# A change to a kernel

A Trainium2 kernel in Tile for eight cores. Each change is traced through the code before it is run; then its result is given, and at the end why.

## The inputs

From the reference program:

~~~python
D_MODEL = 1024
BATCH = 1
SEQ = 512
DEPTH = 1
CHUNK = 64
MIX_A_WIDTH = D_MODEL // 2
MIX_B_WIDTH = D_MODEL - MIX_A_WIDTH
A_GROUPS = 8
A_GROUP_DIM = MIX_A_WIDTH // A_GROUPS
A_BLOCK = 128
B_HEADS = 8
B_HEAD_DIM = MIX_B_WIDTH // B_HEADS
B_LEFT_CHUNKS = 8
B_BAND = (B_LEFT_CHUNKS + 1) * CHUNK
REL_CLIP = 128
PEER_HEADS = 8
PEER_NKEYS = 128
PEER_EXPERTS = PEER_NKEYS * PEER_NKEYS
PEER_QDIM = 256
PEER_HALF = PEER_QDIM // 2
PEER_TOPK = 16
PEER_TOKEN_BLOCK = 128
IN_COLS = 2 * MIX_A_WIDTH + 3 * MIX_B_WIDTH
EPS = 1e-6
NEG_INF = -1e30
kernel_name = "hybrid_gmlp_chunkattn_peer_block"
_drawn_inputs = setup_float32
def setup_float32(seed: int = 0) -> dict:
    key = jax.random.key(0)
    ks = jax.random.split(key, 16)
    f32 = jnp.float32
    nrm = lambda k, shape, sc: jax.random.normal(k, shape, f32) * sc
    return {
        "x": nrm(ks[0], (BATCH, SEQ, D_MODEL), 1.0),
        "ln_mix_g": 1.0 + nrm(ks[1], (DEPTH, D_MODEL), 0.02),
        "w_in": nrm(ks[2], (DEPTH, D_MODEL, IN_COLS), D_MODEL ** -0.5),
        "gmlp_norm_g": 1.0 + nrm(ks[3], (DEPTH, MIX_A_WIDTH), 0.02),
        "gmlp_w_s": nrm(ks[4], (DEPTH, A_GROUPS, A_BLOCK, A_BLOCK), A_BLOCK ** -0.5),
        "gmlp_b_s": 1.0 + nrm(ks[5], (DEPTH, A_GROUPS, A_BLOCK), 0.1),
        "q_norm_g": 1.0 + nrm(ks[6], (DEPTH, B_HEAD_DIM), 0.02),
        "k_norm_g": 1.0 + nrm(ks[7], (DEPTH, B_HEAD_DIM), 0.02),
        "rel_bias": nrm(ks[8], (DEPTH, B_HEADS, 2 * REL_CLIP + 1), 0.1),
        "w_out": nrm(ks[9], (DEPTH, D_MODEL, D_MODEL), D_MODEL ** -0.5),
        "ln_ffn_g": 1.0 + nrm(ks[10], (DEPTH, D_MODEL), 0.02),
        "peer_w_query": nrm(ks[11], (DEPTH, D_MODEL, PEER_HEADS * PEER_QDIM), D_MODEL ** -0.5),
        "peer_sub_keys": nrm(ks[12], (DEPTH, PEER_HEADS, 2, PEER_NKEYS, PEER_HALF), PEER_HALF ** -0.5),
        "peer_u": nrm(ks[13], (DEPTH, PEER_EXPERTS, D_MODEL), D_MODEL ** -0.5),
        "peer_v": nrm(ks[14], (DEPTH, PEER_EXPERTS, D_MODEL), 0.1),
    }
def setup_float32(seed=0):
    import zlib
    import numpy as np
    out = dict(_drawn_inputs(seed))
    spreads = {}
    factors = {'ln_mix_g': 3.742,
     'gmlp_norm_g': 23.152,
     'q_norm_g': 8.0,
     'k_norm_g': 8.0,
     'rel_bias': 23.138,
     'ln_ffn_g': 64.0,
     'gmlp_b_s': 3.573}
    for name, (base, spread) in spreads.items():
        noise = np.random.default_rng([zlib.crc32(name.encode()), seed]).standard_normal(out[name].shape)
        drawn = base * np.exp(spread * noise) if base else spread * noise
        out[name] = __import__('jax').numpy.asarray(drawn.astype(out[name].dtype))
    for name, factor in factors.items():
        out[name] = (out[name] * factor).astype(out[name].dtype)
    return out
def setup_inputs():
    return {k: jnp.asarray(v).astype(jnp.bfloat16) for k, v in setup_float32(0).items()}
~~~

## The kernel

This version passes the check below. Parts that the changes do not touch are left out, as marked.

~~~python
import collections
import contextlib
import concourse.bass as bass
from concourse import mybir
F32 = mybir.dt.float32
BF = mybir.dt.bfloat16
FR = mybir.dt.float32r
FH = mybir.dt.float16
U32 = mybir.dt.uint32
I32 = mybir.dt.int32
AF = mybir.ActivationFunctionType
ALU = mybir.AluOpType
AX = mybir.AxisListType
ET = mybir.EngineType
GROUPS = [list(range(8))]
EPS = 1e-6
NT = 6
NEG = -1e30
STARTS = [0, 16, 24, 29, 33, 36, 38, 40] + list(range(42, 50))
COUNTS = [16, 8, 5, 4, 3, 2, 2, 2]
def input_shard_spec():
    c = ("core_a", "core_b", "hbm")
# ... lines 23 to 31 left out
    }
def kernel(tc, ins, outs):
    with tc.manual_schedule(engines={ET.PE, ET.Activation, ET.DVE, ET.SP}):
        _body(tc, ins, outs)
def _body(tc, ins, outs):
    nc = tc.nc
    V, S, P, T, Y = nc.vector, nc.scalar, nc.gpsimd, nc.tensor, nc.sync
    def exchange(out, in_, stream, behind=(), **kw):
        block = nc.cur_bb.bb.instructions
        n = len(block)
        with tc.collective(replica_groups=GROUPS, shared_outs=[out], sems=1, stream=stream) as cc:
            (sem,) = cc.sems
            inc = cc.remote_dma_broadcast_einops(out, in_, remote_sem=sem, **kw)
            cc.wait_inc(sem, inc, acquire=[out])
        for first in behind:
            after(first, next(i for i in block[n:] if i.engine == ET.Pool), "ahead of the exchange on its engine")
        return block[-1]
    def inst(i):
        return i if isinstance(i, mybir.Instruction) else i.ins
    def after(first, then, reason):
        tc.add_manual_dep(inst(then), inst(first).name, mybir.DependencyInfo(mybir.DependencyClass.Sync, mybir.DependencyReason.DATA), reason=reason)
    with contextlib.ExitStack() as st:
        sb = st.enter_context(tc.tile_pool(name="sb", bufs=1))
        tk = st.enter_context(tc.tile_pool(name="tk", bufs=1))
        ps = st.enter_context(tc.tile_pool(name="ps", bufs=1, space=bass.MemoryType.PSUM))
        dr = st.enter_context(tc.tile_pool(name="dr", bufs=1, space=bass.MemoryType.DRAM))
        def psA(shape, dt, name):
            return ps.tile(shape, dt, name=name, tag="A", bufs=2)
        def psB(shape, dt, name):
            return ps.tile(shape, dt, name=name, tag="B", bufs=2)
        def psC(shape, dt, name):
            return ps.tile(shape, dt, name=name, tag="C", bufs=2)
        def psU(shape, dt, name):
            return ps.tile(shape, dt, name=name, tag="U", bufs=2)
        early = contextlib.ExitStack()
        er = early.enter_context(tc.tile_pool(name="early", bufs=1))
        first = contextlib.ExitStack()
        fr = first.enter_context(tc.tile_pool(name="first", bufs=1, side="right"))
        fill = collections.deque()
        def F(engines):
            for e in engines:
                if fill:
                    fill.popleft()(e)
        pid = S.partition_id()
        idb = sb.tile([128, 128], BF, name="idb")
        P.memset(idb[:], 1.0)
        P.affine_select(out=idb[:], in_=idb[:], pattern=[[-1, 128]], compare_op=ALU.is_equal, fill=0.0, base=0, channel_multiplier=1)
        vecs = sb.tile([32, 128], BF, name="vecs")
        V.memset(vecs[:], 0.0)
        Y.dma_start(out=vecs[0:8, :], in_=ins["ln_mix_g"][0].rearrange("(k p) -> k p", p=128))
        x = [er.tile([128, 1024], BF, name="xin", tag="big", bufs=8) for _ in range(4)]
        def load_x(a):
            Y.dma_start(out=x[a][:], in_=ins["x"][0][128 * a:128 * a + 128, :])
        win = fr.tile([128, 8, 5, 64], BF, name="win")
        def load_w(eng, index, j):
            eng.dma_start(
                out=win[:, :, j, :],
                in_=ins["w_in"][0][:, bass.ds(index * 64 + 512 * j, 64)].rearrange("(k p) c -> p k c", p=128),
            )
        for j in range(3):
            load_w(S, pid, j)
        rb = er.tile([1, 257], BF, name="rb")
        Y.dma_start(out=rb[:], in_=ins["rel_bias"][0])
        load_x(0)
        load_x(1)
        dum = sb.tile([1, 8], F32, name="dum")
        V.memset(dum[:], 0.0)
        S.activation(out=dum[:, 0:1], in_=dum[:, 1:2], func=AF.Gelu_apprx_tanh)
        pidy = Y.partition_id()
        load_w(Y, pidy, 3)
# ... lines 102 to 104 left out
        wsr = er.tile([128, 128], BF, name="wsr")
        Y.dma_start(out=wsr[:], in_=ins["gmlp_w_s"][0, 0])
        sk = er.tile([128, 2, 128], BF, name="sk")
        gvb = er.tile([128, 64], BF, name="gvb")
        Y.dma_start(out=gvb[:], in_=ins["gmlp_norm_g"][0].partition_broadcast(128))
        UT = sb.tile([128, 16, 8, 128], BF, name="UT")
        for i in range(NT):
            Y.dma_start_transpose(out=UT[:, i], in_=ins["peer_u"][0][128 * i:128 * i + 128, :])
        Y.dma_start(out=sk[:], in_=ins["peer_sub_keys"][0, 0].rearrange("h k d -> k h d"))
        P.dma_start(out=vecs[17:18, 0:64], in_=ins["q_norm_g"][0:1, :])
        P.dma_start(out=vecs[18:19, 0:64], in_=ins["k_norm_g"][0:1, :])
        P.dma_start(out=vecs[8:16, :], in_=ins["ln_ffn_g"][0].rearrange("(k p) -> k p", p=128))
        P.dma_start(out=vecs[16:17, :], in_=ins["gmlp_b_s"][0])
        idf = sb.tile([128, 128], F32, name="idf")
        P.tensor_copy(idf[:], idb[:])
        ones = sb.tile([32, 128], F32, name="ones")
        V.memset(ones[:], 1.0)
        onesb = sb.tile([128, 1], BF, name="onesb")
        V.memset(onesb[:], 1.0)
        pw = sb.tile([128, 8], F32, name="pw")
        V.memset(pw[:], -0.5)
        idz = sb.tile([32, 64], BF, name="idz")
        V.memset(idz[:], 0.0)
        V.tensor_copy(idz[:, 0:32], idb[0:32, 0:32])
        cst = sb.tile([128, 2, 16], BF, name="cst")
        for j in range(16):
            V.memset(cst[:, 0, j:j + 1], float(STARTS[j]))
            V.memset(cst[:, 1, j:j + 1], float(STARTS[j] - (STARTS[j - 1] if j else 0)))
        erow = er.tile([1, 640], BF, name="erow")
        V.memset(erow[:, 639:640], 0.0)
        warm = psA([128, 8, 128], BF, "warm")
        def dummy(n):
            for i in range(n):
                T.transpose(warm[:, i % 8, :], idb[:], idb[:])
        dummy(10)
        def warmup(n):
            w = psU([128, 8, 128], BF, "u_p")
            for i in range(n):
                T.transpose(w[:, i % 8, :], idb[:], idb[:])
        gcol = sb.tile([128, 32], F32, name="gcol")
        gcol_p = psC([128, 8], BF, "gcol_p")
        T.transpose(gcol_p[:], vecs[0:8, :], idb[0:8, 0:8])
        V.tensor_copy(gcol[:, 0:8], gcol_p[:])
        def rsqrt_mean(out, ss, n):
            V.tensor_scalar(out=out, in0=ss, scalar1=1.0 / n, scalar2=EPS, op0=ALU.mult, op1=ALU.add)
            return P.tensor_tensor(out=out, in0=out, in1=pw[0:out.shape[0], 0:out.free_size()], op=ALU.pow)
        wp = fr.tile([128, 8, 5, 64], FR, name="wp")
        for j in range(5):
            P.tensor_copy(wp[:, :, j, :], win[:, :, j, :])
        ssx = er.tile([128, 4], F32, name="ssx")
        rx = er.tile([128, 4], F32, name="rx")
        junk = er.tile([128, 1024], BF, name="junk")
        uvg = er.tile([128, 4, 2, 64], F32, name="uvg")
        qkv = er.tile([128, 4, 3, 64], F32, name="qkv")
        va = er.tile([128, 4, 64], BF, name="va")
        ssv = [er.tile([128, 2], F32, name=f"ssv{h}") for h in range(2)]
        ssvr = [er.tile([128, 8, 2], F32, name=f"ssvr{h}") for h in range(2)]
        xT = [fr.tile([128, 8, 256], FR, name=f"xT{h}") for h in range(2)]
# ... lines 163 to 180 left out
        def proj_act(a):
            h, j = a // 2, a % 2
            S.activation(out=uvg[:, a, :, :].rearrange("p j c -> p (j c)"), in_=pps[a][:, 0:128], func=AF.Gelu_apprx_tanh, scale=rx[:, a:a + 1])
            S.activation(out=junk[:, 0:64], in_=uvg[:, a, 1, :], func=AF.Square, accum_out=ssv[h][:, j:j + 1])
        def proj_dve(a):
            V.tensor_scalar(out=qkv[:, a, :, :].rearrange("p j c -> p (j c)"), in0=pps[a][:, 128:320], scalar1=rx[:, a:a + 1], scalar2=None, op0=ALU.mult)
# ... lines 187 to 189 left out
        escr = dr.tile([1, 640], BF, name="escr")
        P.dma_start(out=escr[:], in_=erow[:])
        biasr = er.tile([128, 512], BF, name="biasr")
        eap = escr[:]
        bias_in = P.dma_start(out=biasr[:], in_=bass.AP(eap.tensor, eap.offset, [[1, 128], [1, 512]]))
        gqk = er.tile([64, 1], F32, name="gqk")
        gm1 = er.tile([128, 1], F32, name="gm1")
        gm2 = er.tile([1, 1], F32, name="gm2")
        wT = er.tile([128, 128], FR, name="wT")
        kyT = er.tile([128, 2, 128], FR, name="kyT")
        gmax = sb.tile([128, 1], F32, name="gmax")
        gsc = er.tile([128, 8], F32, name="gsc")
        ginv = er.tile([128, 1], F32, name="ginv")
# ... lines 203 to 217 left out
        def consts_d():
            sk_p = psC([128, 2, 128], BF, "sk_p")
            T.transpose(sk_p[:, 0, :], sk[:, 0, :], idb[:])
            T.transpose(sk_p[:, 1, :], sk[:, 1, :], idb[:])
            V.tensor_copy(kyT[:], sk_p[:])
        def consts_c():
            gmx_p = psC([128, 1], F32, "gmx_p")
            T.matmul(gmx_p[:], lhsT=ones[0:1, :], rhs=gm2[:], start=True, stop=True)
            V.tensor_scalar(out=gmax[:], in0=gmx_p[:], scalar1=1e-30, scalar2=None, op0=ALU.max)
            V.reciprocal(ginv[:], gmax[:])
            V.tensor_scalar(out=gsc[:], in0=gcol[:, 8:16], scalar1=ginv[:], scalar2=None, op0=ALU.mult)
        xo = []
        for h in range(2):
            xh = er.tile([32, 1024], BF, name=f"xo{h}")
            for j in range(2):
                Y.dma_start(out=xh[16 * j:16 * j + 16, :], in_=ins["x"][0][bass.ds(pidy * 16 + 128 * (2 * h + j), 16), :])
            xo.append(xh)
        wo = er.tile([128, 8, 1024], BF, name="wo")
        wq = er.tile([128, 8, 256], BF, name="wq")
        def load_wo(pieces, then=None):
            for i, hf in pieces:
                d = Y.dma_start(
                    out=wo[64 * hf:64 * hf + 64, 4 * i:4 * i + 4, :],
                    in_=ins["w_out"][0][512 * hf + 256 * i:512 * hf + 256 * i + 256, :].rearrange("(r p) d -> p r d", p=64),
                )
                if then is not None:
                    after(then, d, "the exchange goes first")
        def load_wq(then):
            d = Y.dma_start(out=wq[:], in_=ins["peer_w_query"][0].rearrange("(k p) c -> p k c", p=128))
            after(then, d, "the exchange goes first")
        U = []
        def load_u(n, then):
            for _ in range(n):
                i = NT + len(U)
                ui = er.tile([128, 1024], BF, name="ui", tag="big", bufs=8)
                d = Y.dma_start(out=ui[:], in_=ins["peer_u"][0][128 * i:128 * i + 128, :])
                after(then, d, "the exchange goes first")
                U.append(ui)
        def ut(i):
            def f(eng):
                u_p = psU([128, 8, 128], BF, "u_p")
                for k in range(8):
                    T.transpose(u_p[:, k, :], U[i - NT][:, 128 * k:128 * k + 128], idb[:])
                if eng == "v":
                    V.tensor_copy(UT[:, i], u_p[:])
                else:
                    S.activation(out=UT[:, i], in_=u_p[:], func=AF.Copy)
            return f
        for i in range(NT, 16):
            fill.append(ut(i))
        kT = er.tile([64, 512], FR, name="kT")
        rq, kn, qT, qkps = {}, {}, {}, {}
        pows = []
        def norm_a(h):
            t0, t1 = 2 * h, 2 * h + 2
            sq = er.tile([128, 2, 2, 64], F32, name="sq", bufs=2)
            V.tensor_tensor(out=sq[:], in0=qkv[:, t0:t1, 0:2, :], in1=qkv[:, t0:t1, 0:2, :], op=ALU.mult)
            r = er.tile([128, 4], F32, name="rqk", bufs=2)
            V.tensor_reduce(out=r[:], in_=sq[:].rearrange("p a j c -> p (a j) c"), axis=AX.X, op=ALU.add)
            pows.append(rsqrt_mean(r[:], r[:], 64.0))
            rq[h] = r[:].rearrange("p (a j) -> p a j", j=2)
            V.tensor_copy(va[:, t0:t1], qkv[:, t0:t1, 2, :])
            qk_p = psB([64, 2, 256], F32, "qk_p")
            for j in range(2):
                T.transpose(qk_p[:, 0, 128 * j:128 * j + 128], qkv[:, t0 + j, 0, :], idf[:])
            qkps[h] = qk_p
        def norm_b(h):
            t0, t1 = 2 * h, 2 * h + 2
            kn[h] = kk = er.tile([128, 2, 64], F32, name="kn", bufs=2)
            V.tensor_tensor(out=kk[:], in0=qkv[:, t0:t1, 1, :], in1=rq[h][:, :, 1].unsqueeze(2).to_broadcast([128, 2, 64]), op=ALU.mult)
        def norm_c(h):
# ... lines 289 to 291 left out
            q = er.tile([64, 256], FR, name="qT", bufs=2)
# ... lines 293 to 295 left out
        mix = [er.tile([128, 2, 128], F32, name=f"mix{h}") for h in range(2)]
        sps, prs, dens = {}, {}, {}
        def att_s(a):
            h, j = a // 2, a % 2
            n = 128 * (a + 1)
            s_p = psA([128, 512], F32, "s_p")
            T.matmul(s_p[:, 0:n], lhsT=qT[h][:, 128 * j:128 * j + 128], rhs=kT[:, 0:n], start=True, stop=True)
            sps[a] = s_p
        def att_max(a):
            h, j = a // 2, a % 2
            n = 128 * (a + 1)
            ss = er.tile([128, 512], F32, name="ss", bufs=2)
            V.scalar_tensor_tensor(out=ss[:, 0:n], in0=sps[a][:, 0:n], scalar=rq[h][:, j, 0:1], in1=bias[:, 512 - n:512], op0=ALU.mult, op1=ALU.add)
            nmx = er.tile([128, 1], F32, name="nmx", bufs=2)
            den = er.tile([128, 1], F32, name="den", bufs=2)
            V.tensor_reduce(out=nmx[:], in_=ss[:, 0:n], axis=AX.X, op=ALU.max, negate=True)
            pr = er.tile([128, 512], BF, name="pr", bufs=2)
            S.activation(out=pr[:, 0:n], in_=ss[:, 0:n], func=AF.Exp, bias=nmx[:], accum_out=den[:])
            prs[a], dens[a] = pr, den
        def att_t(a):
            pT_p = psB([128, 4, 128], BF, "pT_p")
            for i in range(a + 1):
                T.transpose(pT_p[:, i, :], prs[a][:, 128 * i:128 * i + 128], idb[:])
            pT = er.tile([128, 4, 128], BF, name="pT", bufs=2)
            V.tensor_copy(pT[:, 0:a + 1, :], pT_p[:, 0:a + 1, :])
            rden = er.tile([128, 1], F32, name="rden", bufs=2)
            V.reciprocal(rden[:], dens[a][:])
            prs[a], dens[a] = pT, rden
        def att_o(a):
            h, j = a // 2, a % 2
            o_p = psC([128, 64], F32, "o_p")
            for i in range(a + 1):
                T.matmul(o_p[:], lhsT=prs[a][:, i, :], rhs=va[:, i, :], start=(i == 0), stop=(i == a))
            V.tensor_scalar(out=mix[h][:, j, 64:128], in0=o_p[:], scalar1=dens[a][:], scalar2=None, op0=ALU.mult)
        rvs, vns = {}, {}
        def gate_a(h):
            rv = er.tile([128, 2], F32, name="rv", bufs=2)
            V.tensor_reduce(out=rv[:], in_=ssvr[h][:].rearrange("p r f -> p f r"), axis=AX.X, op=ALU.add)
            rsqrt_mean(rv[:], rv[:], 512.0)
            rvs[h] = rv
        def gate_b(h):
            t0, t1 = 2 * h, 2 * h + 2
            vn = er.tile([128, 2, 64], FR, name="vn", bufs=2)
            for j in range(2):
                V.scalar_tensor_tensor(out=vn[:, j, :], in0=uvg[:, t0 + j, 1, :], scalar=rvs[h][:, j:j + 1], in1=gvb[:], op0=ALU.mult, op1=ALU.mult)
            sp_p = psC([128, 2, 64], F32, "sp_p")
            T.matmul(sp_p[:].rearrange("p a c -> p (a c)"), lhsT=wT[:], rhs=vn[:].rearrange("p a c -> p (a c)"), start=True, stop=True)
            V.scalar_tensor_tensor(out=mix[h][:, :, 0:64], in0=sp_p[:], scalar=gcol[:, 16:17], in1=uvg[:, t0:t1, 0, :], op0=ALU.add, op1=ALU.mult)
        mR = {}
        mixdone = []
        got_m = []
        def mix_t(h):
            m_p = psB([128, 2, 128], F32, "m_p")
            for j in range(2):
                T.transpose(m_p[:, j, :], mix[h][:, j, :], idf[:])
            mT = er.tile([128, 8, 2, 2, 16], BF, name=f"mT{h}")
            m_v = m_p[:].rearrange("p a (s t) -> p s a t", t=16)
            V.tensor_copy(mT[:, :, 0], m_v)
            mixdone.append(V.tensor_tensor(out=mT[:, :, 1], in0=m_v, in1=mT[:, :, 0], op=ALU.subtract))
            m = er.tile([128, 8, 64], BF, name=f"mR{h}")
            got_m.append(exchange(m[:], mT[:].rearrange("p s h a t -> p s (h a t)"), "m", rearrange="R p S f -> S p R f", behind=(bias_in, pows[0])))
            mR[h] = m
        got = []
        x1ps = {}
        x1T, xa, xgs, r1s, sqs = {}, {}, {}, {}, {}
        def x1_a(h):
            x1_p = psC([128, 8, 2, 32], F32, "x1_p")
            for r in range(-1, 8):
                for k in range(8):
                    o = x1_p[:, k, :, :].rearrange("p h t -> p (h t)")
                    if r < 0:
                        T.matmul(o, lhsT=xo[h][:, 128 * k:128 * k + 128], rhs=idz[:], start=(k == 0), stop=False)
                    else:
                        m = T.matmul(o, lhsT=wo[:, r, 128 * k:128 * k + 128], rhs=mR[h][:, r, :], start=False, stop=(r == 7 and k == 7))
                    if r == 0 and k == 0:
                        got.append(m)
            x1ps[h] = x1_p
        def x1_e(h):
            x1_p = x1ps[h]
            xl = er.tile([128, 8, 32], F32, name="xl", bufs=2)
            S.activation(out=xl[:], in_=x1_p[:, :, 1, :], func=AF.Copy)
            x1 = sb.tile([128, 8, 32], FR, name=f"x1T{h}")
            V.tensor_tensor(out=x1[:], in0=x1_p[:, :, 0, :], in1=xl[:], op=ALU.add)
            x1T[h] = x1
            sqx = er.tile([128, 8, 32], BF, name="sqx", bufs=2)
            S.activation(out=sqx[:], in_=x1[:].bitcast(F32), func=AF.Square)
            xg = er.tile([128, 8, 32], F32, name="xg", bufs=2)
            V.tensor_tensor(out=xg[:], in0=x1[:].bitcast(F32), in1=gsc[:].unsqueeze(2).to_broadcast([128, 8, 32]), op=ALU.mult)
            xgs[h], sqs[h] = xg, sqx
        def x1_b(h):
            ssx_p = psC([32, 1], F32, "ssx_p")
            for k in range(8):
                T.matmul(ssx_p[:], lhsT=sqs[h][:, k, :], rhs=onesb[:], start=(k == 0), stop=(k == 7))
            r1 = er.tile([32, 1], F32, name="r1", bufs=2)
            rsqrt_mean(r1[:], ssx_p[:], 1024.0)
            r1s[h] = r1
        def x1_c(h):
            dg = er.tile([32, 32], F32, name="dg", bufs=2)
            V.tensor_scalar(out=dg[:], in0=idf[0:32, 0:32], scalar1=r1s[h][:], scalar2=None, op0=ALU.mult)
            r1_p = psC([128, 32], F32, "r1_p")
            T.matmul(r1_p[:], lhsT=ones[:], rhs=dg[:], start=True, stop=True)
            xb = er.tile([128, 8, 32], FH, name=f"xb{h}")
            V.tensor_tensor(out=xb[:], in0=xgs[h][:], in1=r1_p[:].unsqueeze(1).to_broadcast([128, 8, 32]), op=ALU.mult)
            xah = sb.tile([128, 8, 8, 32], FH, name=f"xa{h}")
            exchange(xah[:].rearrange("p r k t -> p r (k t)"), xb[:].rearrange("p k t -> p (k t)"), "x", repeat="R p f -> S p R f", behind=(bias_in, pows[0]))
            xa[h] = xah
        sc = {}
        qlast = []
        def query(h):
            qq_p = psA([128, 2, 256], F32, "qq_p")
            for hf in range(2):
                for k in range(8):
                    m = T.matmul(qq_p[:, hf, :], lhsT=wq[:, k, 128 * hf:128 * hf + 128], rhs=xa[h][:, :, k, :].rearrange("p r (a t) -> p a r t", a=2), start=(k == 0), stop=(k == 7))
            got.append(m)
            qq = er.tile([128, 2, 256], FR, name="qq", bufs=2)
            V.tensor_scalar(out=qq[:], in0=qq_p[:], scalar1=gmax[:], scalar2=None, op0=ALU.mult)
            return qq
        def scores(h, qq):
            sch = sb.tile([128, 2, 2, 128], F32, name=f"sc{h}")
            sc_p = psC([128, 2, 2, 128], F32, "sc_p")
            for j in range(2):
                for hf in range(2):
                    m = T.matmul(sc_p[:, j, hf, :], lhsT=qq[:, hf, 128 * j:128 * j + 128], rhs=kyT[:, hf, :], start=True, stop=True)
            S.activation(out=sch[:], in_=sc_p[:], func=AF.Copy)
            sc[h] = sch
            qlast.append(m)
        hT = [sb.tile([128, 16, 2, 128], BF, name=f"hT{h}") for h in range(2)]
        H = collections.deque()
# ... lines 424 to 437 left out
        def G(n=1):
            for _ in range(min(n, len(H))):
                h, i, f = H.popleft()
                while fill and 16 - len(fill) <= i:
                    F("s")
                f()
        tks, sls = {}, {}
        def topk_a(h):
            v16 = tk.tile([128, 2, 2, 16], F32, name="v16", bufs=2)
            ix = tk.tile([128, 2, 16, 2], U32, name="ix", bufs=2)
            rows = [(a, hf) for a in range(2) for hf in range(2)]
            tmps = {}
            for step in range(5):
                for a, hf in rows:
                    row = sc[h][:, a, hf, :]
                    if step == 0:
                        V.max(v16[:, a, hf, 0:8], row)
                        yield
                    elif step == 1:
                        tmps[a, hf] = tk.tile([128, 128], F32, name="tmp", bufs=4)
                        V.match_replace(tmps[a, hf][:], v16[:, a, hf, 0:8], row, -3.0e38)
                        yield
                    elif step == 2:
                        V.max(v16[:, a, hf, 8:16], tmps[a, hf][:])
                        yield
                    elif step == 3:
                        V.max_index(ix[:, hf, 0:8, a], v16[:, a, hf, 0:8], row)
                        yield
                    else:
                        V.max_index(ix[:, hf, 8:16, a], v16[:, a, hf, 8:16], tmps[a, hf][:])
                        yield
            tks[h] = (v16, ix)
        def topk_b(h):
            v16, ix = tks[h]
            cand = tk.tile([128, 2, 50], F32, name="cand", bufs=2)
            for j, n in enumerate(COUNTS):
                V.tensor_tensor(out=cand[:, :, STARTS[j]:STARTS[j] + n], in0=v16[:, :, 1, 0:n], in1=v16[:, :, 0, j:j + 1].to_broadcast([128, 2, n]), op=ALU.add)
                yield
            V.tensor_tensor(out=cand[:, :, 42:50], in0=v16[:, :, 0, 8:16], in1=v16[:, :, 1, 0:1].to_broadcast([128, 2, 8]), op=ALU.add)
            yield
            best = tk.tile([128, 2, 16], F32, name="best", bufs=2)
            pos = tk.tile([128, 16, 2], U32, name="pos", bufs=2)
            tmp = tk.tile([128, 2, 50], F32, name="tmpc", bufs=2)
            for a in range(2):
                V.max(best[:, a, 0:8], cand[:, a, :])
                yield
            ixb = tk.tile([128, 2, 16, 2], BF, name="ixb", bufs=2)
            V.tensor_copy(ixb[:], ix[:])
            yield
            for a in range(2):
                V.match_replace(tmp[:, a, :], best[:, a, 0:8], cand[:, a, :], -3.0e38)
                yield
            di0 = tk.tile([128, 16, 2], BF, name="di0", bufs=2)
            V.tensor_copy(di0[:, 0:1, :], ixb[:, 0, 0:1, :])
            yield
            for a in range(2):
                V.max(best[:, a, 8:16], tmp[:, a, :])
                yield
            V.tensor_tensor(out=di0[:, 1:16, :], in0=ixb[:, 0, 1:16, :], in1=ixb[:, 0, 0:15, :], op=ALU.subtract)
            yield
            for a in range(2):
                V.max_index(pos[:, 0:8, a], best[:, a, 0:8], cand[:, a, :])
                yield
                V.max_index(pos[:, 8:16, a], best[:, a, 8:16], tmp[:, a, :])
                yield
            ee = tk.tile([128, 2, 16], F32, name="ee", bufs=2)
            V.tensor_tensor(out=ee[:], in0=best[:], in1=best[:, :, 0:1].to_broadcast([128, 2, 16]), op=ALU.subtract)
            yield
            tks[h] = (ixb, di0, pos, ee)
        def softmax_exp(h):
            ee = tks[h][3]
            S.activation(out=ee[:], in_=ee[:], func=AF.Tanh, scale=0.5)
        def topk_c(h):
            ixb, di0, pos, th = tks[h]
            ee = tk.tile([128, 2, 16], F32, name="ee2", bufs=2)
            V.tensor_scalar(out=ee[:], in0=th[:], scalar1=-1.0, scalar2=1.0, op0=ALU.mult, op1=ALU.add)
            yield
            V.reciprocal(ee[:], ee[:])
            yield
            V.scalar_tensor_tensor(out=ee[:], in0=th[:], scalar=1.0, in1=ee[:], op0=ALU.add, op1=ALU.mult)
            yield
            posb = tk.tile([128, 32], BF, name="posb", bufs=2)
            V.tensor_copy(posb[:], pos[:].rearrange("p k a -> p (k a)"))
            yield
            slot = tk.tile([128, 3, 2, 16], BF, name="slot", bufs=2)
            ge = tk.tile([128, 16, 32], BF, name="ge", bufs=2)
            V.tensor_tensor(out=ge[:], in0=posb[:].unsqueeze(1).to_broadcast([128, 16, 32]), in1=cs[:, 0], op=ALU.is_ge)
            yield
            m12 = tk.tile([128, 16, 2, 32], BF, name="m12", bufs=2)
            V.tensor_tensor(out=m12[:, :, 1, :], in0=ge[:], in1=cs[:, 1], op=ALU.mult)
            yield
            V.tensor_tensor(out=m12[:, :, 0, :].rearrange("p j (k a) -> p j k a", a=2), in0=ge[:].rearrange("p j (k a) -> p j k a", a=2), in1=di0[:].unsqueeze(2).to_broadcast([128, 16, 16, 2]), op=ALU.mult)
            yield
            for w in (8, 4, 2, 1):
                V.tensor_tensor(out=m12[:, 0:w], in0=m12[:, 0:w], in1=m12[:, w:2 * w], op=ALU.add)
                yield
            k2 = tk.tile([128, 32], BF, name="k2", bufs=2)
            V.tensor_tensor(out=k2[:], in0=posb[:], in1=m12[:, 0, 1], op=ALU.subtract)
            yield
            V.tensor_copy(slot[:, 0].rearrange("p a k -> p k a"), m12[:, 0, 0].rearrange("p (k a) -> p k a", a=2))
            yield
            m3 = tk.tile([128, 16, 32], BF, name="m3", bufs=2)
            m3v = m3[:].rearrange("p j (k a) -> p j k a", a=2)
            V.tensor_tensor(out=m3v, in0=k2[:].rearrange("p (k a) -> p k a", a=2).unsqueeze(1).to_broadcast([128, 16, 16, 2]), in1=iot[:, 0:16, 0:2].unsqueeze(2).to_broadcast([128, 16, 16, 2]), op=ALU.is_equal)
            yield
            es = tk.tile([128, 2], F32, name="es", bufs=2)
            V.tensor_reduce(out=es[:], in_=ee[:], axis=AX.X, op=ALU.add)
            yield
            V.tensor_tensor(out=m3v, in0=m3v, in1=ixb[:, 1].unsqueeze(2).to_broadcast([128, 16, 16, 2]), op=ALU.mult)
            yield
            V.reciprocal(es[:], es[:])
            yield
            for w in (8, 4, 2, 1):
                V.tensor_tensor(out=m3[:, 0:w], in0=m3[:, 0:w], in1=m3[:, w:2 * w], op=ALU.add)
                yield
                if w == 8:
                    V.tensor_tensor(out=slot[:, 2], in0=ee[:], in1=es[:].unsqueeze(2).to_broadcast([128, 2, 16]), op=ALU.mult)
                    yield
            V.tensor_copy(slot[:, 1].rearrange("p a k -> p k a"), m3[:, 0].rearrange("p (k a) -> p k a", a=2))
            yield
            sls[h] = slot
        srecv = {}
        def slots(h):
            slot = sls[h]
            ssend = tk.tile([16, 3, 8, 2, 16], BF, name="ssend", bufs=2)
            sp = psB([16, 3, 2, 128], BF, "slot_p")
            for q in range(3):
                for a in range(2):
                    T.transpose(sp[:, q, a, :], slot[:, q, a, :], idb[:])
            for q in range(3):
                V.tensor_copy(ssend[:, q], sp[:, q].rearrange("p a (s t) -> p s a t", t=16))
            sr = tk.tile([128, 3, 32], BF, name=f"srecv{h}")
            exchange(sr[:], ssend[:].rearrange("k q s a t -> k q (s a t)"), "s", rearrange="R k q (S t) -> S (R k) q t", behind=(mixdone[0],))
            srecv[h] = sr
        wrs, cr = {}, {}
        def w_prep(h):
            i1 = tk.tile([128, 32], I32, name="i1", bufs=2)
            V.tensor_copy(i1[:], srecv[h][:, 0, :])
            yield
            lo = tk.tile([128, 32], I32, name="lo", bufs=2)
            V.tensor_scalar(out=lo[:], in0=i1[:], scalar1=15, scalar2=None, op0=ALU.bitwise_and)
            yield
            hi = tk.tile([128, 32], I32, name="hi", bufs=2)
            V.tensor_scalar(out=hi[:], in0=i1[:], scalar1=4, scalar2=None, op0=ALU.logical_shift_right)
            yield
            lohi = tk.tile([128, 2, 32], BF, name="lohi", bufs=2)
            V.tensor_copy(lohi[:, 0], lo[:])
            yield
            V.tensor_copy(lohi[:, 1], hi[:])
            yield
            Rr = lt.tile([128, 16, 4, 8], BF, name="Rr", bufs=2)
            V.tensor_tensor(out=Rr[:], in0=lohi[:, 0].rearrange("p (g t) -> p g t", t=8).unsqueeze(1).to_broadcast([128, 16, 4, 8]), in1=iot[:, 0:16, :].unsqueeze(2).to_broadcast([128, 16, 4, 8]), op=ALU.is_equal)
            yield
            Cg = lt.tile([128, 8, 4, 8], BF, name="Cg", bufs=2)
            V.tensor_tensor(out=Cg[:], in0=lohi[:, 1].rearrange("p (g t) -> p g t", t=8).unsqueeze(1).to_broadcast([128, 8, 4, 8]), in1=iot[:, 0:8, :].unsqueeze(2).to_broadcast([128, 8, 4, 8]), op=ALU.is_equal)
            yield
            V.tensor_tensor(out=Cg[:], in0=Cg[:], in1=srecv[h][:, 2, :].rearrange("p (g t) -> p g t", t=8).unsqueeze(1).to_broadcast([128, 8, 4, 8]), op=ALU.mult)
            yield
            cr[h] = (Cg, Rr)
        ws_t = {}
        ab = {}
        def w_onehots(h, g):
            Cg, Rr = cr[h]
            A = lt.tile([128, 8, 16, 8], BF, name="A", bufs=3)
            Bm = lt.tile([128, 128, 8], BF, name="Bm", bufs=3)
            V.tensor_tensor(out=Bm[:], in0=srecv[h][:, 1, 8 * g:8 * g + 8].unsqueeze(1).to_broadcast([128, 128, 8]), in1=iot[:], op=ALU.is_equal)
            yield
            V.tensor_tensor(out=A[:], in0=Cg[:, :, g, :].unsqueeze(2).to_broadcast([128, 8, 16, 8]), in1=Rr[:, :, g, :].unsqueeze(1).to_broadcast([128, 8, 16, 8]), op=ALU.mult)
            ab[h, g] = (A, Bm)
            yield
        def w_mm(h, g):
            a = 2 * h + g // 2
            if g % 2 == 0:
                ws_t[a] = lt.tile([128, 8, 16, 16], BF, name="ws", bufs=2)
                wrs[a] = lt.tile([128, 8, 16, 16], BF, name="wr", bufs=4)
            A, Bm = ab[h, g]
            Av = A[:].rearrange("p c r t -> p (c r) t")
            for hh in range(2):
                w_p = psB([128, 4, 128], F32, "w_p")
                for t in range(4):
                    T.matmul(w_p[:, t, :], lhsT=Bm[:, :, 4 * hh + t], rhs=Av[:, :, 4 * hh + t], start=True, stop=True)
                o = 8 * (g % 2) + 4 * hh
                S.activation(out=ws_t[a][:].rearrange("p c i t -> p (c i) t")[:, :, o:o + 4], in_=w_p[:].rearrange("p t i -> p i t"), func=AF.Copy)
            if g % 2 == 1:
                exchange(wrs[a][:].rearrange("p c i t -> p c (i t)"), ws_t[a][:].rearrange("p c i t -> p c (i t)"), "w", rearrange="R p S f -> S p R f")
        def weight(a):
            h, j = a // 2, a % 2
            for i4 in range(4):
                hv = hT[h][:, 4 * i4:4 * i4 + 4, j, :].rearrange("p i (r t) -> p i r t", t=16)
                V.tensor_tensor(out=hv, in0=hv, in1=wrs[a][:, :, 4 * i4:4 * i4 + 4, :].rearrange("p r i t -> p i r t"), op=ALU.mult)
        def weave(*gens):
            gens = list(gens)
            while gens:
                for g in list(gens):
                    if next(g, None) is None and g.gi_frame is None:
                        gens.remove(g)
        def chain(*gens):
            for g in gens:
                yield from g
# ... lines 637 to 655 left out
        S.activation(out=dum[:, 2:3], in_=uvg[0:1, 1, 0, 0:1], func=AF.Exp)
# ... lines 657 to 659 left out
        got_n = exchange(ssvr[0][:], ssv[0][:], "n", repeat="R p f -> S p R f", behind=(bias_in, pows[0]))
# ... lines 661 to 664 left out
        flip = er.tile([128, 128], BF, name="flip")
        P.memset(flip[:], 1.0)
        P.affine_select(out=flip[:], in_=flip[:], pattern=[[1, 128]], compare_op=ALU.is_equal, fill=0.0, base=-127, channel_multiplier=1)
        bias_p = psA([128, 512], F32, "bias_p")
        T.matmul(bias_p[:], lhsT=flip[:], rhs=biasr[:], start=True, stop=True)
        bias = er.tile([128, 512], BF, name="bias")
        S.activation(out=bias[:], in_=bias_p[:], func=AF.Copy)
        warmup(6)
        norm_b(0)
        norm_c(0)
        warmup(8)
        V.memset(bias[0:64, 448:512], NEG)
        att_s(0)
        att_s(1)
        warmup(14)
        att_max(0)
        att_max(1)
        square_x(3)
        att_t(0)
        consts_c()
        warmup(5)
        att_t(1)
        att_o(0)
        gate_a(0)
        att_o(1)
        rsqrt_mean(rx[:, 2:4], ssx[:, 2:4], 1024.0)
        project(2)
        gate_b(0)
        mix_t(0)
        load_wq(got_m[0])
        load_u(10, got_m[0])
        project(3)
        proj_act(2)
        proj_act(3)
        S.activation(out=dum[:, 2:3], in_=uvg[0:1, 3, 0, 0:1], func=AF.Exp)
        proj_dve(2)
        proj_dve(3)
        norm_a(1)
        exchange(ssvr[1][:], ssv[1][:], "n", repeat="R p f -> S p R f", behind=(pows[1], mixdone[0]))
        first.close()
        vp = st.enter_context(tc.tile_pool(name="vp", bufs=1, side="right", reuse_waits="tile"))
        consts_d()
        norm_b(1)
        warmup(4)
        x1_a(0)
        x1_e(0)
        norm_c(1)
        x1_b(0)
        F("s")
        att_s(2)
        att_s(3)
        x1_c(0)
        F("s")
        att_max(2)
        gate_a(1)
        att_max(3)
        att_t(2)
        F("s")
        qq0 = query(0)
        gate_b(1)
        att_t(3)
        scores(0, qq0)
        att_o(2)
        att_o(3)
        S.activation(out=dum[:, 4:5], in_=dens[3][0:1, :], func=AF.Gelu_apprx_tanh)
        mix_t(1)
        io_i = sb.tile([128, 128], I32, name="io_i")
        late = P.iota(io_i[:], pattern=[[1, 128]], base=0, channel_multiplier=0)
        after(mixdone[1], late, "off the first part's way")
        iot = sb.tile([128, 128, 8], BF, name="iot")
        P.tensor_copy(iot[:], io_i[:].unsqueeze(2).to_broadcast([128, 128, 8]))
        cs = sb.tile([128, 2, 16, 32], BF, name="cs")
        late = P.tensor_copy(cs[:], cst[:].unsqueeze(3).to_broadcast([128, 2, 16, 32]))
        after(mixdone[1], late, "off the first part's way")
        idr = sb.tile([128, 128], FR, name="idr")
        late = P.tensor_copy(idr[:], idf[:])
        after(mixdone[1], late, "off the first part's way")
        VV = vp.tile([128, 16, 1024], BF, name="VV")
        vd = []
        def load_v():
            for i in range(16):
                d = Y.dma_start(out=VV[:, i, :], in_=ins["peer_v"][0][128 * i:128 * i + 128, :])
                after(qlast[1] if i < 3 else vd[i - 3], d, "the second half's queries come first, then three loads in flight")
                vd.append(d)
        F("s")
        G(1)
        F("s")
        G(1)
        weave(topk_a(0))
        x1_a(1)
        x1_e(1)
        F("s")
        x1_b(1)
        G(1)
        F("s")
        x1_c(1)
        weave(topk_b(0))
        softmax_exp(0)
        weave(topk_c(0))
        for _ in range(3):
            G(1)
            F("s")
        G(3)
        slots(0)
        qq1 = query(1)
        G(1)
        scores(1, qq1)
        load_v()
        early.close()
        lt = st.enter_context(tc.tile_pool(name="late", bufs=1, reuse_waits="tile"))
        weave(topk_a(1))
        weave(w_prep(0))
        for g in range(4):
            weave(w_onehots(0, g))
            G(2)
            w_mm(0, g)
        weave(topk_b(1))
        softmax_exp(1)
        weave(topk_c(1))
        G(6)
        slots(1)
        weight(0)
        G(2)
        weave(w_prep(1))
        for g in range(4):
            weave(w_onehots(1, g))
            G(1)
            w_mm(1, g)
        sel = sb.tile([128, 16], BF, name="sel")
        with nc.allow_low_precision(reason="sum of one-hots"):
            V.tensor_reduce(out=sel[:], in_=idb[:].rearrange("p (r t) -> p t r", t=16), axis=AX.X, op=ALU.add)
        G(len(H))
        def v_block(a, dh):
            h, j = a // 2, a % 2
            y_p = psA([128, 512], F32, "y_p")
            for i in range(16):
                T.matmul(y_p[:], lhsT=hT[h][:, i, j, :], rhs=VV[:, i, 512 * dh:512 * dh + 512], start=(i == 0), stop=(i == 15))
            ys = lt.tile([128, 512], BF, name="ys", bufs=2)
            S.activation(out=ys[:], in_=y_p[:], func=AF.Copy)
            yr = lt.tile([128, 512], BF, name="yr", bufs=2)
            exchange(yr[:], ys[:], "y", rearrange="R (S t) f -> S (R t) f")
            return yr
        def finish(a, dh, yr):
            h, j = a // 2, a % 2
            o_p = psC([16, 512], F32, "fin_p")
            for k in range(4):
                T.matmul(o_p[:, 128 * k:128 * k + 128], lhsT=x1T[h][:, 4 * dh + k, 16 * j:16 * j + 16], rhs=idr[:], start=(k == 0), stop=False)
            T.matmul(o_p[:], lhsT=sel[:], rhs=yr[:], start=False, stop=True)
            ob = lt.tile([16, 512], BF, name="ob", bufs=2)
            S.activation(out=ob[:], in_=o_p[:], func=AF.Copy)
            of = lt.tile([128, 512], BF, name="of", bufs=2)
            exchange(of[:], ob[:], "o", repeat="R p f -> S (R p) f")
            Y.dma_start(out=outs[0][0][128 * a:128 * a + 128, 512 * dh:512 * dh + 512], in_=of[:])
        prev = None
        for a in range(4):
            for dh in range(2):
                yr = v_block(a, dh)
                if dh == 0 and a < 3:
                    weight(a + 1)
                if prev:
                    finish(*prev)
                prev = (a, dh, yr)
        finish(*prev)
~~~

## The check

Each version is built for the chip and then run in the instruction-level simulator with its race detector on. The run must end, and the outputs must be finite and agree with the reference within bounds. A version can fail by a data race, a semaphore race, a deadlock, NaN or inf, wrong values, a read of memory that it has not written, or a refusal by the build. The simulator fills memory that was never written with NaN and refuses most reads of bytes that still belong to an earlier tile. Tile gives a tile its slot at its first write; tiles of one tag take their slots in the order in which the code first writes them, while other ready work may be reordered; a deadlock over slots is found when the kernel is built.

## Change 1, to the kernel above

~~~diff
--- before.py
+++ after.py
@@ -79,7 +79,7 @@
         vecs = sb.tile([32, 128], BF, name="vecs")
         V.memset(vecs[:], 0.0)
         Y.dma_start(out=vecs[0:8, :], in_=ins["ln_mix_g"][0].rearrange("(k p) -> k p", p=128))
-        x = [er.tile([128, 1024], BF, name="xin", tag="big", bufs=8) for _ in range(4)]
+        x = [er.tile([128, 1024], BF, name="xin", tag="big", bufs=6) for _ in range(4)]
         def load_x(a):
             Y.dma_start(out=x[a][:], in_=ins["x"][0][128 * a:128 * a + 128, :])
         win = fr.tile([128, 8, 5, 64], BF, name="win")
@@ -117,6 +117,8 @@
         P.dma_start(out=vecs[16:17, :], in_=ins["gmlp_b_s"][0])
         idf = sb.tile([128, 128], F32, name="idf")
         P.tensor_copy(idf[:], idb[:])
+        idr = sb.tile([128, 128], FR, name="idr")
+        P.tensor_copy(idr[:], idf[:])
         ones = sb.tile([32, 128], F32, name="ones")
         V.memset(ones[:], 1.0)
         onesb = sb.tile([128, 1], BF, name="onesb")
@@ -249,7 +251,7 @@
         def load_u(n, then):
             for _ in range(n):
                 i = NT + len(U)
-                ui = er.tile([128, 1024], BF, name="ui", tag="big", bufs=8)
+                ui = er.tile([128, 1024], BF, name="ui", tag="big", bufs=6)
                 d = Y.dma_start(out=ui[:], in_=ins["peer_u"][0][128 * i:128 * i + 128, :])
                 after(then, d, "the exchange goes first")
                 U.append(ui)
@@ -357,7 +359,28 @@
             mR[h] = m
         got = []
         x1ps = {}
+        x1n = {}
         x1T, xa, xgs, r1s, sqs = {}, {}, {}, {}, {}
+        def x1_rest(h):
+            x1_e(h)
+            yield
+            x1_b(h)
+            yield
+            G(1)
+            F("s")
+            x1_c(h)
+            yield
+        def mix_rest(h):
+            gate_b(h)
+            yield
+            att_t(2 * h + 1)
+            yield
+            att_o(2 * h)
+            yield
+            att_o(2 * h + 1)
+            yield
+            mix_t(h)
+            yield
         def x1_a(h):
             x1_p = psC([128, 8, 2, 32], F32, "x1_p")
             for r in range(-1, 8):
@@ -374,7 +397,7 @@
             x1_p = x1ps[h]
             xl = er.tile([128, 8, 32], F32, name="xl", bufs=2)
             S.activation(out=xl[:], in_=x1_p[:, :, 1, :], func=AF.Copy)
-            x1 = sb.tile([128, 8, 32], FR, name=f"x1T{h}")
+            x1 = er.tile([128, 8, 32], FR, name=f"x1T{h}")
             V.tensor_tensor(out=x1[:], in0=x1_p[:, :, 0, :], in1=xl[:], op=ALU.add)
             x1T[h] = x1
             sqx = er.tile([128, 8, 32], BF, name="sqx", bufs=2)
@@ -382,6 +405,13 @@
             xg = er.tile([128, 8, 32], F32, name="xg", bufs=2)
             V.tensor_tensor(out=xg[:], in0=x1[:].bitcast(F32), in1=gsc[:].unsqueeze(2).to_broadcast([128, 8, 32]), op=ALU.mult)
             xgs[h], sqs[h] = xg, sqx
+        def x1_n(h):
+            x1n[h] = sb.tile([32, 1024], F32, name=f"x1n{h}")
+            for dh in range(2):
+                n_p = psC([32, 512], F32, "n_p")
+                for k in range(4):
+                    T.matmul(n_p[:, 128 * k:128 * k + 128], lhsT=x1T[h][:, 4 * dh + k, :], rhs=idr[:], start=True, stop=True)
+                S.activation(out=x1n[h][:, 512 * dh:512 * dh + 512], in_=n_p[:], func=AF.Copy)
         def x1_b(h):
             ssx_p = psC([32, 1], F32, "ssx_p")
             for k in range(8):
@@ -520,10 +550,10 @@
             V.tensor_copy(posb[:], pos[:].rearrange("p k a -> p (k a)"))
             yield
             slot = tk.tile([128, 3, 2, 16], BF, name="slot", bufs=2)
-            ge = tk.tile([128, 16, 32], BF, name="ge", bufs=2)
+            ge = tk.tile([128, 16, 32], BF, name="ge", bufs=1)
             V.tensor_tensor(out=ge[:], in0=posb[:].unsqueeze(1).to_broadcast([128, 16, 32]), in1=cs[:, 0], op=ALU.is_ge)
             yield
-            m12 = tk.tile([128, 16, 2, 32], BF, name="m12", bufs=2)
+            m12 = tk.tile([128, 16, 2, 32], BF, name="m12", bufs=1)
             V.tensor_tensor(out=m12[:, :, 1, :], in0=ge[:], in1=cs[:, 1], op=ALU.mult)
             yield
             V.tensor_tensor(out=m12[:, :, 0, :].rearrange("p j (k a) -> p j k a", a=2), in0=ge[:].rearrange("p j (k a) -> p j k a", a=2), in1=di0[:].unsqueeze(2).to_broadcast([128, 16, 16, 2]), op=ALU.mult)
@@ -536,7 +566,7 @@
             yield
             V.tensor_copy(slot[:, 0].rearrange("p a k -> p k a"), m12[:, 0, 0].rearrange("p (k a) -> p k a", a=2))
             yield
-            m3 = tk.tile([128, 16, 32], BF, name="m3", bufs=2)
+            m3 = tk.tile([128, 16, 32], BF, name="m3", bufs=1)
             m3v = m3[:].rearrange("p j (k a) -> p j k a", a=2)
             V.tensor_tensor(out=m3v, in0=k2[:].rearrange("p (k a) -> p k a", a=2).unsqueeze(1).to_broadcast([128, 16, 16, 2]), in1=iot[:, 0:16, 0:2].unsqueeze(2).to_broadcast([128, 16, 16, 2]), op=ALU.is_equal)
             yield
@@ -559,7 +589,7 @@
         srecv = {}
         def slots(h):
             slot = sls[h]
-            ssend = tk.tile([16, 3, 8, 2, 16], BF, name="ssend", bufs=2)
+            ssend = tk.tile([16, 3, 8, 2, 16], BF, name="ssend", bufs=1)
             sp = psB([16, 3, 2, 128], BF, "slot_p")
             for q in range(3):
                 for a in range(2):
@@ -692,7 +722,6 @@
         gate_b(0)
         mix_t(0)
         load_wq(got_m[0])
-        load_u(10, got_m[0])
         project(3)
         proj_act(2)
         proj_act(3)
@@ -700,7 +729,8 @@
         proj_dve(2)
         proj_dve(3)
         norm_a(1)
-        exchange(ssvr[1][:], ssv[1][:], "n", repeat="R p f -> S p R f", behind=(pows[1], mixdone[0]))
+        got_n = exchange(ssvr[1][:], ssv[1][:], "n", repeat="R p f -> S p R f", behind=(pows[1], mixdone[0]))
+        load_u(3, got_n)
         first.close()
         vp = st.enter_context(tc.tile_pool(name="vp", bufs=1, side="right", reuse_waits="tile"))
         consts_d()
@@ -710,24 +740,30 @@
         x1_e(0)
         norm_c(1)
         x1_b(0)
-        F("s")
         att_s(2)
         att_s(3)
         x1_c(0)
+        x1_n(0)
         F("s")
         att_max(2)
         gate_a(1)
         att_max(3)
+        S.activation(out=dum[:, 4:5], in_=dens[3][0:1, :], func=AF.Gelu_apprx_tanh)
         att_t(2)
         F("s")
+        warmup(8)
         qq0 = query(0)
-        gate_b(1)
-        att_t(3)
+        load_u(7, got[1])
+        G(1)
         scores(0, qq0)
-        att_o(2)
-        att_o(3)
-        S.activation(out=dum[:, 4:5], in_=dens[3][0:1, :], func=AF.Gelu_apprx_tanh)
-        mix_t(1)
+        weave(topk_a(0), mix_rest(1))
+        VV = vp.tile([128, 16, 1024], BF, name="VV")
+        vd = []
+        def load_v():
+            for i in range(16):
+                d = Y.dma_start(out=VV[:, i, :], in_=ins["peer_v"][0][128 * i:128 * i + 128, :])
+                after(qlast[1] if i < 3 else vd[i - 3], d, "the second half's queries come first, then three loads in flight")
+                vd.append(d)
         io_i = sb.tile([128, 128], I32, name="io_i")
         late = P.iota(io_i[:], pattern=[[1, 128]], base=0, channel_multiplier=0)
         after(mixdone[1], late, "off the first part's way")
@@ -736,92 +772,79 @@
         cs = sb.tile([128, 2, 16, 32], BF, name="cs")
         late = P.tensor_copy(cs[:], cst[:].unsqueeze(3).to_broadcast([128, 2, 16, 32]))
         after(mixdone[1], late, "off the first part's way")
-        idr = sb.tile([128, 128], FR, name="idr")
-        late = P.tensor_copy(idr[:], idf[:])
-        after(mixdone[1], late, "off the first part's way")
-        VV = vp.tile([128, 16, 1024], BF, name="VV")
-        vd = []
-        def load_v():
-            for i in range(16):
-                d = Y.dma_start(out=VV[:, i, :], in_=ins["peer_v"][0][128 * i:128 * i + 128, :])
-                after(qlast[1] if i < 3 else vd[i - 3], d, "the second half's queries come first, then three loads in flight")
-                vd.append(d)
+        G(1)
         F("s")
         G(1)
         F("s")
-        G(1)
-        weave(topk_a(0))
-        x1_a(1)
-        x1_e(1)
-        F("s")
-        x1_b(1)
-        G(1)
-        F("s")
-        x1_c(1)
         weave(topk_b(0))
         softmax_exp(0)
-        weave(topk_c(0))
+        x1_a(1)
+        F("s")
+        tc0 = topk_c(0)
+        for _ in range(6):
+            next(tc0)
+        weave(x1_rest(1), tc0)
         for _ in range(3):
             G(1)
             F("s")
-        G(3)
+        G(1)
         slots(0)
+        x1_n(1)
         qq1 = query(1)
         G(1)
         scores(1, qq1)
         load_v()
         early.close()
         lt = st.enter_context(tc.tile_pool(name="late", bufs=1, reuse_waits="tile"))
-        weave(topk_a(1))
         weave(w_prep(0))
+        G(4)
+        weave(topk_a(1), chain(*[w_onehots(0, g) for g in range(4)]))
         for g in range(4):
-            weave(w_onehots(0, g))
-            G(2)
             w_mm(0, g)
+            G(1)
         weave(topk_b(1))
         softmax_exp(1)
         weave(topk_c(1))
-        G(6)
+        G(7)
         slots(1)
         weight(0)
-        G(2)
+        G(3)
         weave(w_prep(1))
         for g in range(4):
             weave(w_onehots(1, g))
             G(1)
             w_mm(1, g)
-        sel = sb.tile([128, 16], BF, name="sel")
+        sel = sb.tile([128, 3, 16], BF, name="sel")
+        V.memset(sel[:], 0.0)
         with nc.allow_low_precision(reason="sum of one-hots"):
-            V.tensor_reduce(out=sel[:], in_=idb[:].rearrange("p (r t) -> p t r", t=16), axis=AX.X, op=ALU.add)
+            V.tensor_reduce(out=sel[:, 1, :], in_=idb[:].rearrange("p (r t) -> p t r", t=16), axis=AX.X, op=ALU.add)
         G(len(H))
-        def v_block(a, dh):
+        def v_block(a, c, n):
             h, j = a // 2, a % 2
             y_p = psA([128, 512], F32, "y_p")
             for i in range(16):
-                T.matmul(y_p[:], lhsT=hT[h][:, i, j, :], rhs=VV[:, i, 512 * dh:512 * dh + 512], start=(i == 0), stop=(i == 15))
+                T.matmul(y_p[:, 0:n], lhsT=hT[h][:, i, j, :], rhs=VV[:, i, c:c + n], start=(i == 0), stop=(i == 15))
             ys = lt.tile([128, 512], BF, name="ys", bufs=2)
-            S.activation(out=ys[:], in_=y_p[:], func=AF.Copy)
+            S.activation(out=ys[:, 0:n], in_=y_p[:, 0:n], func=AF.Copy)
             yr = lt.tile([128, 512], BF, name="yr", bufs=2)
-            exchange(yr[:], ys[:], "y", rearrange="R (S t) f -> S (R t) f")
+            exchange(yr[:, 0:n], ys[:, 0:n], "y", rearrange="R (S t) f -> S (R t) f")
             return yr
-        def finish(a, dh, yr):
+        def finish(a, c, n, yr):
             h, j = a // 2, a % 2
-            o_p = psC([16, 512], F32, "fin_p")
-            for k in range(4):
-                T.matmul(o_p[:, 128 * k:128 * k + 128], lhsT=x1T[h][:, 4 * dh + k, 16 * j:16 * j + 16], rhs=idr[:], start=(k == 0), stop=False)
-            T.matmul(o_p[:], lhsT=sel[:], rhs=yr[:], start=False, stop=True)
-            ob = lt.tile([16, 512], BF, name="ob", bufs=2)
-            S.activation(out=ob[:], in_=o_p[:], func=AF.Copy)
+            o_p = psC([32, 512], F32, "fin_p")
+            T.matmul(o_p[:, 0:n], lhsT=sel[:, 1 - j:3 - j, :].rearrange("p z t -> p (z t)"), rhs=yr[:, 0:n], start=True, stop=True)
+            ob = lt.tile([32, 512], BF, name="ob", bufs=2)
+            V.tensor_tensor(out=ob[:, 0:n], in0=o_p[:, 0:n], in1=x1n[h][:, c:c + n], op=ALU.add)
             of = lt.tile([128, 512], BF, name="of", bufs=2)
-            exchange(of[:], ob[:], "o", repeat="R p f -> S (R p) f")
-            Y.dma_start(out=outs[0][0][128 * a:128 * a + 128, 512 * dh:512 * dh + 512], in_=of[:])
+            exchange(of[:, 0:n], ob[16 * j:16 * j + 16, 0:n], "o", repeat="R p f -> S (R p) f")
+            Y.dma_start(out=outs[0][0][128 * a:128 * a + 128, c:c + n], in_=of[:, 0:n])
         prev = None
-        for a in range(4):
-            for dh in range(2):
-                yr = v_block(a, dh)
-                if dh == 0 and a < 3:
-                    weight(a + 1)
-                if prev:
-                    finish(*prev)
-                prev = (a, dh, yr)
+        blocks = [(a, 512 * dh, 512) for a in range(4) for dh in range(2)][:-1] + [(3, 512, 256), (3, 768, 256)]
+        for a, c, n in blocks:
+            yr = v_block(a, c, n)
+            if c == 0 and a < 3:
+                weight(a + 1)
+            if prev:
+                finish(*prev)
+            prev = (a, c, n, yr)
         finish(*prev)
~~~

### Trace

**Step 1. The hunks in the diff's order.**
- Tag "big" in `er`: `bufs` goes from 8 to 6 (`xin`, `ui`).
- `idr` is now written early on Pool, after `idf`.
- New generators `x1_rest`, `mix_rest`; dict `x1n`.
- `x1T` moves from `sb` to `er`. New `x1_n`: tag C tile `n_p`, `sb` tile `x1n`.
- `ge`, `m12`, `m3`, `ssend`: `bufs` goes from 2 to 1.
- `load_u(10, got_m[0])` becomes `load_u(3, got_n)` and `load_u(7, got[1])`.
- Calls of `F`, `G`, `topk_a`, `topk_c`, `x1_*` and the dummy Gelu are reordered; one-hots are built ahead of `w_mm`.
- `sel` becomes `[128, 3, 16]`; `finish` gives 32 rows; the last block is split in two.

**Step 2. Early `idr`.** `P.tensor_copy(idr[:], idf[:])` follows the write of `idf` on Pool, and Tile tracks that dependency. Its first reader is `x1_n(0)`. Both operands are in SBUF.

**Step 3. `x1T` in a pool that closes.** The only late reader was the old `finish`, which used it as `lhsT`. The new `finish` reads `x1n[h]` from `sb`. `x1_n(1)` stands before `early.close()`, so no late read of `x1T` remains.

**Step 4. `x1_n`.** `lhsT=x1T[h][:, 4*dh+k, :]` is [128, 32] and `idr` is [128, 128], both FR; the output is [32, 128] at columns 128k of `n_p`, exactly 2 KiB. Each matmul has `start=True`. Does clearing bits over the bank hurt? The Trainium skill (PSUM) states that `first_mm` clears bits and not data, and each column range is written once. dh=0 gives d 0–511 and dh=1 gives 512–1023. This is correct.

**Step 5. `finish`.** For j=0, `sel[:, 1:3]` is (sum, zeros); rows 0–15 hold the sum. For j=1, `sel[:, 0:2]` is (zeros, sum); rows 16–31 hold it. `x1n` rows follow the `xo` order 16j+t, so `ob[16*j:16*j+16]` is the right token block. VectorE takes one PSUM input and one SBUF input, both at partition 0, which is legal. The memset of `sel` precedes the reduce into `sel[:, 1, :]`.
The blocks are seven of 512 columns, then (3, 512, 256) and (3, 768, 256); all 1024 columns of a=3 are covered. `weight(a+1)` runs at c=0 for a=0, 1, 2. The exchange from partition 16 is a DMA source, and dim 0 steps partitions.

**Step 6. The moved Gelu.** `dens[3]` now holds `den`, written by `att_max(3)` through `accum_out` just before. It is a written tile.

**Step 7. `got` indices.** `x1_a(0)` appends once, at r=0, k=0: `got[0]`. `query(0)` appends `got[1]`. `load_u(7, got[1])` stands after `query(0)`, so the index exists.

**Step 8. Six slots of "big".** x takes 0–3, ui0 and ui1 take 4 and 5, ui2–ui5 take x's slots, ui6 and ui7 follow ui0 and ui1, ui8 follows ui2, and ui9 follows ui3. Does the SP queue stall for ever at ui8? It waits for `ut(8)`, whose transposes need ui2, loaded earlier on SP. The next SP work is `load_v`, on which `ut(8)` does not depend. No cycle arises here.

**Step 9. Generators and single buffers.** Six `next(tc0)` calls take `ee`, the reciprocal, the product, `posb`, `ge` and the first `m12` product. `weave` then continues the same generator. The second `m12`, `ge` and `m3` follow the first ones' readers on DVE. `ssend` for h=1 waits for the first slot exchange, which needs nothing later.
One-hots for g=0..3 are traced before `w_mm(0, 0)` while A has three slots. A of g=3 waits for `w_mm(0, 0)` on PE, which needs only A and Bm of g=0, so this order can proceed.

**Step 10. Are all ten `ut` calls made before `early.close()`?** `for i in range(NT, 16): fill.append(ut(i))` puts in ten, ut(6)–ut(15). The old code calls `F` ten times before the close: after `x1_b(0)`, after `x1_c(0)`, after `att_t(2)`, twice between the G calls, after `x1_e(1)`, after `x1_b(1)`, and three in the loop.
In the new code the one after `x1_b(0)` is gone. The remaining calls are: after `x1_n(0)` (1), after `att_t(2)` (2), two between G calls (3, 4), after `x1_a(1)` (5), in `x1_rest(1)` (6), and three in the loop (9). That is nine, reaching ut(14).

**Step 11. Does `G` pull the tenth?** It calls `F` only while `16 - len(fill) <= i`. The G calls before the close are: one before `scores(0)`, two around the F calls, one in `x1_rest`, three in the loop, one before `slots(0)` and one after `query(1)`, nine in all. `h_unit` and the filling of H are left out. The G totals fit 32 units (31 by count, then `G(len(H))`), and units of h=1 cannot come first because `xa[1]` does not exist at the first G calls. With i ascending, the nine units have i=0..8, and `16 - len(fill)` is already 7 or more at the first. Nothing extra is pulled.

**Step 12. Following ut(15).** After the close, `G(4)` takes i=9..12, then `w_mm(0, 0)` with i=13, `w_mm(0, 1)` with i=14, and `w_mm(0, 2)` with i=15. There `16 - 1 <= 15` holds, so `F("s")` traces `T.transpose(u_p..., U[9]...)`. `U[9]` is an `er` tile, and `er` has been closed; `lt` has been opened over its space.

**Step 13. What stands in those bytes?** "big" is the first tag of `er`, with 6 × 2048 = 12288 bytes. If tags are laid out in code order, `lt` places Rr in 0–2047, Cg in 2048–3071, A in 3072–9215 and Bm in 9216–15359. Every "big" slot then meets a `lt` tile; ui9 in slot 1 (2048–4095) meets Cg and the first A.
`reuse_waits="tile"` makes these writes wait for the old tile's release, and a release depends on all accessors, ut(15) among them. ut(15) stands on PE behind `w_mm(0, 0)`–`w_mm(0, 2)`, PE is kept in code order, and those matmuls read A, made from Cg. Thus Cg waits for ut(15), and ut(15) waits for matmuls that need Cg. If the release ignored accessors after the close, ut(15) would instead read overwritten bytes.

**Step 14. Space.** `sb` grows by 8192 − 2048 + 64 bytes, `er` shrinks by 4096 − 2048, and `tk` shrinks by 1024 + 2048 + 1024 + 1536 = 5632. Growth is small, and the total cannot be formed.

**Step 15. Weighing.** The new arithmetic, masks and index lists close. One fault stays open: the tenth transpose of `peer_u` is issued after its pool is closed, behind matmuls that use the pool's successor. It does not depend on timing. The likeliest first symptom is a cycle over slots found by the build; a read of overwritten bytes is the next likeliest. The hidden H order and the exact layout leave some doubt. The forecast is a deadlock.

Verdict before the run: it deadlocks (chance of passing: 17 in 100).

### Result

The version deadlocked.

~~~text
concourse.bass_interp.DeadlockException: Deadlock detected!
Core 0, ins I-1263, BassTilePoolBoundary (release boundary of pool early) from kernel.py::797 deadlocked waiting for instruction I-1427, InstMatmult from kernel.py::262 to complete in instruction I-1263
Core 0, ins I-1263, BassTilePoolBoundary (release boundary of pool early) from kernel.py::797 deadlocked waiting for instruction I-1429, InstMatmult from kernel.py::262 to complete in instruction I-1263
Core 0, ins I-1263, BassTilePoolBoundary (release boundary of pool early) fr
~~~

## Trying a fix

Steps 10 to 13 found it: `BassTilePoolBoundary` I-1263, `early.close()` at line 797, waits for I-1427 and I-1429, `ut`'s transposes at line 262; the message is cut. A tenth `F` before the close must replace the dropped one; after `scores(1, qq1)`, the moved loads stay intact.

~~~diff
--- before.py
+++ after.py
@@ -794,4 +794,5 @@
         G(1)
         scores(1, qq1)
+        F("s")
         load_v()
         early.close()
~~~

The tenth call traces `ut(15)` before `early.close()`, so the last read of a "big" tile no longer stands behind matmuls that use `lt`. `U[9]` waits only for `ut(9)`, an earlier call, and no tile is added, so the space is unchanged. The risk is a second fault that the deadlock hid: the four one-hots over three slots of A, or a left-out unit of `H`. Both look sound from the printed lines, so a pass is likely. Chance of passing: 88 in 100.

The patched version passed the check.

The pass confirms that the tenth `F` before the close suffices; the patched version was not run on a chip. It cures the fault and keeps the change, giving up only the late `ut(15)` among the `G` units. By the printed lines the spot after `x1_b(0)` should also serve, since `load_u(3, got_n)` stands before it and the order of the pieces stays; it was not tried. The forecast's "`U[9]` waits only for `ut(9)`" is false: `after(then, d, ...)` also makes its load wait for `got[1]`. The forecast's sound one-hot order agrees with the pass.

## Why change 1 failed

The rule is that a pool's release boundary waits for the instructions that read its tiles, those traced after the close included. It comes from the release, which depends on all accessors. The message prints this half: I-1263 waits for transposes of `ut`. The other half is read from the code: tiles of `lt`, opened over the space of `er`, wait for the old readers, and the transposes stand on PE behind `w_mm` matmuls that read those tiles. Before the change, ten `F` calls stood ahead of `early.close()`, one for each piece in `fill`, so the `while` in `G` found nothing left to pull after it.

On a chip. The build stops while the instructions are being ordered, so no program exists and nothing reaches a chip.

The trace in hindsight. The forecast was right. Step 10 decided it, and step 12 followed the leftover piece past the close.

Steps 11 and 12 rested on the left-out `h_unit` and filling of H; that some transposes of `ut` fall after the boundary is now confirmed, the exact unit is not. Step 13's byte layout was a guess, and the run does not confirm it: the message names the boundary of the whole pool as the waiter, and its printed part does not show which tiles of `lt` wait in turn. Its doubt between a cycle and a read of overwritten bytes is settled for the cycle. Of step 14's space sum, the pass of the patched version, which adds no tile, shows that the tiles fit.

To carry over. When calls that drain a deferred queue are moved or removed around a pool's close, count the queue's pieces against the drains issued before the close, and check which later loop would pull a leftover piece that still reads the closed pool.
